# A change to a kernel

A Trainium2 kernel in raw Bass. Each change is traced through the code before it is run; then its result is given, and at the end why.

## The inputs

From the reference program:

~~~python
D_MODEL = 1024
BATCH = 1
SEQ = 256
DEPTH = 2
DEC_BATCH = 8
DEC_SEQ = 8
PAST_LEN = 2048
PAGE_SIZE = 128
POOL_GROUPS = 4
POOL_GROUP_DIM = 128
POOL_WIDTH = POOL_GROUPS * POOL_GROUP_DIM
POOL_WINDOWS = (2, 4, 8, 16)
POOL_BUF = max(POOL_WINDOWS) - 1
POOL_OUT_GROUP = D_MODEL // POOL_GROUPS
CONV_WIDTH = 512
CONV_KERNEL = 31
CONV_BUF = CONV_KERNEL - 1
DN_HEADS = 4
DN_DK = 128
DN_DV = 128
DN_QK = DN_HEADS * DN_DK
DN_V = DN_HEADS * DN_DV
QKV_WIDTH = 2 * DN_QK + DN_V
SHORT_KERNEL = 4
SHORT_BUF = SHORT_KERNEL - 1
CHUNK = 64
N_BRANCH = 3
POOL_OFF = 0
CONV_A_OFF = POOL_OFF + POOL_WIDTH
CONV_B_OFF = CONV_A_OFF + CONV_WIDTH
QKV_OFF = CONV_B_OFF + CONV_WIDTH
Z_OFF = QKV_OFF + QKV_WIDTH
DNA_OFF = Z_OFF + DN_V
DNB_OFF = DNA_OFF + DN_HEADS
GATE_OFF = DNB_OFF + DN_HEADS
IN_COLS = GATE_OFF + N_BRANCH * D_MODEL
D_FF = 2816
N_EXPERTS = 8
TOP_K = 2
D_FF_EXPERT = 1408
N_DENSE = (DEPTH + 1) // 2
N_MOE = DEPTH // 2
DEEPNORM_ALPHA = (2 * DEPTH) ** 0.25
~~~

The reference program's inputs, by name, type and shape:

~~~text
x_prompt: float32 [1, 256, 1024]
x_sample: float32 [8, 8, 1024]
state_pool: float32 [2, 8, 15, 512]
state_conv: float32 [2, 8, 30, 512]
state_qkv_conv: float32 [2, 8, 3, 1536]
state_delta: float32 [2, 8, 4, 128, 128]
w_in: float32 [2, 1024, 6664]
w_pool: float32 [2, 4, 128, 256]
pool_scale: float32 [2, 1024]
w_dw: float32 [2, 31, 512]
b_dw: float32 [2, 512]
conv_ln_g: float32 [2, 512]
conv_ln_b: float32 [2, 512]
w_conv_out: float32 [2, 512, 1024]
w_short: float32 [2, 4, 1536]
a_log: float32 [2, 4]
dt_bias: float32 [2, 4]
dn_norm_g: float32 [2, 128]
w_dn_out: float32 [2, 512, 1024]
w_out: float32 [2, 1024, 1024]
ln1_g: float32 [2, 1024]
ln1_b: float32 [2, 1024]
ffn_wg: float32 [1, 1024, 2816]
ffn_wu: float32 [1, 1024, 2816]
ffn_wd: float32 [1, 2816, 1024]
w_router: float32 [1, 1024, 8]
b_router: float32 [1, 8]
moe_wg: float32 [1, 8, 1024, 1408]
moe_wu: float32 [1, 8, 1024, 1408]
moe_wd: float32 [1, 8, 1408, 1024]
ln2_g: float32 [2, 1024]
ln2_b: float32 [2, 1024]
~~~

## The kernel

This version passes the check below. Parts that the changes do not touch are left out, as marked.

~~~python
import numpy as np
DEPTH, D, SEQ, NSEQ, TS = 2, 1024, 256, 8, 8
T = SEQ + NSEQ * TS
KT = D // 128
H = 4
CK, SK_, PB = 31, 4, 15
CB, SB = CK - 1, SK_ - 1
FT = 11
NE = 8
CAP = 128
ALPHA = (2 * DEPTH) ** 0.25
CHUNK = 64
# ... lines 13 to 30 left out
MG, MU, MD = 8, 8, FT
MN = MG + MU + MD
# ... lines 33 to 35 left out
MPOOL = (3, 6, 9, 12, 19, 22, 25)
PAR = {}
# ... lines 38 to 43 left out
CON = {}
# ... lines 45 to 52 left out
def build(nc, io):
# ... lines 54 to 57 left out
    ALU, ACT, AX = mybir.AluOpType, mybir.ActivationFunctionType, mybir.AxisListType
    ctx = ExitStack()
    with ctx:
# ... lines 61 to 91 left out
        (qxp, qxs, qh, qT, kT, vT, Z, S, oT, tp, ts, TEMP) = lay(
            max(E1, E2), ("qxp", [128, 2, SB + SEQ], f32), ("qxs", [128, 2, NSEQ, SB + TS], f32),
            ("qh", [128, 12, NSEQ, SB], f32),
            ("qT", [128, H, T], f32), ("kT", [128, H, T], f32), ("vT", [128, H, T], f32), ("Z", [128, H, T], f32),
            ("S", [128, H, 128], f32), ("oT", [128, H, T], f32),
            ("tp", [128, 12, SB], f32), ("ts", [128, 12, NSEQ, SB], f32))
# ... lines 98 to 103 left out
        (vblk, _) = lay(E3 - size([1, 2, T]) - 4 * size([1, H, 128]), ("vblk", [64, NSEQ, 128], f32))
        (pw, _) = lay(max(E1, E2), ("pw", [128, 2, PB + SEQ], f32))
# ... lines 106 to 111 left out
        (gexp, _) = lay(HT, ("gexp", [128, NE, 128], f32))
# ... lines 113 to 115 left out
        (yh0, yl0, yh1, rk, rc, _) = lay(ACC + size([128, KT, T]), ("yh0", [128, D], f32r), ("yl0", [128, D], f32r),
                                         ("yh1", [128, D], f32r), ("rk", [128, 5, 3, NE], f32), ("rc", [128, 2, 3, NE, NE], f32))
        (yl1, _) = lay(SQAT, ("yl1", [128, D], f32r))
        assert size([1, D]) <= size([1, KT, NE]) + size([1, NE]) + size([1, 2, T]) + size([1, T])
        yh, yl = (yh0, yh1), (yl0, yl1)
        (sqx, _) = lay(sum(size(s) for s in ([1, NCON], [1, DEPTH, NPAR], [1, KT, T])), ("sqx", [128, KT, T], f32))
        XS = sum(size(s) for s in ([1, NCON], [1, DEPTH, NPAR], [1, KT, T]))
        (xeh, xel, xth, xtl, hTh, hTl, PT, Pm, E7) = lay(
            XS, ("xeh", [128, 2, KT, 2 * CAP], f32r), ("xel", [128, KT, 2 * CAP], f32r),
            ("xth", [128, 3, D], f32r), ("xtl", [128, 3, D], f32r),
            ("hTh", [128, FT, CAP], f32r), ("hTl", [128, FT, CAP], f32r),
            ("PT", [CAP, 2, T], f32r), ("Pm", [128, 2, 3, 2, CAP], f32r))
        assert E7 <= XS + 2 * size([1, KT, T]) + 12 * UNIT * 4
        PS = [ctx.enter_context(nc.psum_tensor(f"ps{i}", [128, 512], f32)) for i in range(8)]
        def sem(name):
            return ctx.enter_context(nc.semaphore(name))
        def C(name, rows=128):
            o, w = CON[name]
            return con[0:rows, o:o + w]
        def ones(rows=128, n=128):
            return C("ones", rows).broadcast_to([rows, n])
        def picked(i):
            o, _ = CON["pick"]
# ... lines 139 to 141 left out
        def P(l, name, i=0):
            o, _ = PAR[name]
            return par[:, l, o + i:o + i + 1]
        def over(ap, n):
            return ap.unsqueeze(1).broadcast_to([ap.shape[0], n, ap.shape[1]])
# ... lines 147 to 153 left out
        hist_zero, vch, ach = sem("hist_zero"), sem("vch"), sem("ach")
# ... lines 155 to 160 left out
        ln_std, ln_norm, aff_done, caff_done = sem("ln_std"), sem("ln_norm"), sem("aff_done"), sem("caff_done")
# ... lines 162 to 173 left out
        f_hhi, f_hlo, acc_init = sem("f_hhi"), sem("f_hlo"), sem("acc_init")
        rt_done, rt_top, rt_exp, gx_made, gb_done, gb_copied = (
            sem("rt_done"), sem("rt_top"), sem("rt_exp"), sem("gx_made"), sem("gb_done"), sem("gb_copied"))
        xsum, asum, fsum, acc_summed = sem("xsum"), sem("asum"), sem("fsum"), sem("acc_summed")
        ab_made, ab_moved, rt_made, rt_moved = sem("ab_made"), sem("ab_moved"), sem("rt_made"), sem("rt_moved")
        pos_done, flag_made, gate_made = sem("pos_done"), sem("flag_made"), sem("gate_made")
        xt_mm, xt_act, xt_dve = sem("xt_mm"), sem("xt_act"), sem("xt_dve")
        m_raw = [sem(f"m_raw{i}") for i in range(MRAW)]
        m_hi, m_lop, m_lod, m_done = sem("m_hi"), sem("m_lop"), sem("m_lod"), sem("m_done")
        m_p, m_pt, m_ptc, m_gs = sem("m_p"), sem("m_pt"), sem("m_ptc"), sem("m_gs")
        m_g, m_xea, m_xev = sem("m_g"), sem("m_xea"), sem("m_xev")
# ... lines 185 to 188 left out
        def rows(t):
            return 128 if t < 2 else 64
        def cols(t):
            return slice(128 * t, 128 * t + rows(t))
# ... lines 193 to 195 left out
        FIRST = [sum(len(groups_of(v)) for v in range(u)) for u in range(NU)]
# ... lines 197 to 199 left out
        def bank_free(eng, l, g):
            n = l * len(GROUPS) + g - 4
            if n >= 0:
                eng.wait_ge(*evicted(*divmod(n, len(GROUPS))))
# ... lines 204 to 244 left out
        def shifts(l, w):
            return 16 * l + 8 * (w - 1)
# ... lines 247 to 252 left out
        def tap_at(l, i, k):
            return (l * (4 - PTAP) + i - PTAP) * CK + k + 1
        def e_range(l):
            return (0, 2) if l == 0 else (2, 2 + NE)
# ... lines 257 to 269 stand in the diff
        STEPS = []
        def whole(u):
            return [("part", (u, p)) for p in range(4)] + [("unit", u)]
        for u in range(N_QKV):
# ... lines 274 to 328 left out
        def _(sp):
# ... lines 330 to 336 left out
            def load_experts(l):
                lo, hi = e_range(l)
                with sp.Fori(lo, hi) as e:
                    for i in range(FU):
                        sp.wait_ge(f_lo, e * FU + (i + 1))
                        k = KT if i < 2 * FT else FT
                        if l == 0:
                            o = i * UNIT if i < 2 * FT else 2 * FT * UNIT + (i - 2 * FT) * FUNIT
                            src = io["w_ffn"][bass.ds(e, 1), :, o:o + k * 128].rearrange("e p n -> p (e n)")
                            dst = fraw[:, i % 5, 0:k * 128]
                        else:
# ... lines 348 to 353 left out
                            dst = fraw[:, i % 5, 0:k * 128].rearrange("p (k n) -> p k n", n=128)
                        sp.dma_start(dst, src).then_inc(fraw_in[i % 5], 16)
            sp.dma_start(X[:, 0:4, :], io["x"][:, 0:4, :]).then_inc(xa_in, 16)
            for l in range(DEPTH):
                load_block(l, 0)
                if l == 0:
                    sp.dma_start(X[:, 4:8, :], io["x"][:, 4:8, :]).then_inc(xb_in, 16)
# ... lines 361 to 365 left out
                if l == 0:
                    for dst, src in ((con[:, :], io["con"]), (wrt[:, :, :], io["w_router"]), (brt[:, :], io["b_router"])):
                        sp.dma_start(dst, src).then_inc(con_in, 16)
                for dst, src in ((wab[:, :, :], io["w_ab"][l]), (cxs[:, :, :, :], io["st_conv"][l]),
                                 (pxs[:, :, :, :], io["st_pool"][l])):
                    sp.dma_start(dst, src).then_inc(state_in, 16)
                for b in range(2, NB):
                    load_block(l, b)
                    if b == (U_G + 20) // 2:
# ... lines 375 to 377 left out
                        for dst, src in ((io["o_conv_p"][l], cxp[:, :, SEQ:]), (io["o_conv_s"][l], cxs[:, :, :, :]),
                                         (io["o_pool_p"][l], pxp[:, :, SEQ:]), (io["o_pool_s"][l], pxs[:, :, :, :]),
                                         (io["o_qkv_p"][l], tp[:, :, :]), (io["o_qkv_s"][l], ts[:, :, :, :])):
                            sp.dma_start(dst, src).then_inc(out_done, 16)
# ... lines 382 to 396 left out
                else:
# ... lines 398 to 404 left out
                    with sp.If(overflow(sp)):
                        sp.wait_ge(m_acc, 4 * NE)
                        load_experts(l)
            for m in range(0, KT, 2):
                sp.wait_ge(aff_done, shifts(DEPTH, 1) - KT + m + 2)
# ... lines 410 to 412 left out
        def _(pool):
# ... lines 414 to 468 left out
        def _(act):
            steps = [0]
            def link(ins):
                steps[0] += 1
                ins.then_inc(ach, 1)
                act.wait_ge(ach, steps[0])
# ... lines 475 to 483 left out
            def unit(l, u):
# ... lines 485 to 487 left out
                bank = gbank(l, FIRST[u])
# ... lines 489 to 538 left out
            def tap(l, i, k):
# ... lines 540 to 545 left out
                dst = cacc[:, i, :] if k == 0 else G[:, 20 + n % 4, :]
# ... lines 547 to 557 left out
            def qact(l, i):
                dst = (qT, kT, vT)[i // 4][:, i % 4, :]
# ... lines 560 to 586 left out
            def ln(l, w):
# ... lines 588 to 599 left out
                if (l, w) == (DEPTH - 1, 2):
                    for m in range(k):
                        act.wait_ge(ln_norm, n0 + m + 1)
                        act.activation(X[:, m, :], X[:, m, :], ACT.Identity, bias=P(l, "ln2_b", m)).then_inc(aff_done, 1)
# ... lines 604 to 630 left out
            def dsplit(l):
                act.wait_ge(unit_done, l * NU + U_YP)
                for i in range(4):
                    act.wait_ge(d_made, l * 8 + 2 * i + 2)
                    act.activation(Xh[:, 4 + i, :], dif[:, i, :], ACT.Copy).then_inc(split_hi, 1)
            def csplit(l):
                for m in range(4):
                    act.wait_ge(csilu, l * 4 + m + 1)
                    act.activation(Xh[:, m, :], cacc[:, m, :], ACT.Copy, scale=0.5).then_inc(split_hi, 1)
            def delta(l, t, name):
# ... lines 641 to 653 left out
                elif name == "cv":
                    act.activation(std[:, :], b[:, 0:T], ACT.Sqrt, scale=1.0 / 512, bias=1e-5).then_inc(inc, 1)
                elif name == "rs":
                    act.activation(std[0:8, :], b[0:8, 0:T], ACT.Sqrt, scale=1.0 / 128, bias=1e-6).then_inc(inc, 1)
# ... lines 658 to 668 left out
                elif name == "NT":
                    act.activation(NT[0:r, :, 0:r], b4[0:r], ACT.Copy).then_inc(inc, 1)
                elif name == "u":
                    if t < 2:
                        act.activation(uu[:, :, :], b4, ACT.Copy).then_inc(inc, 1)
                    else:
                        act.activation(uu[:, :, 0:r], b4, ACT.Copy).then_inc(inc, 1)
                elif name == "w":
                    act.activation(wT[:, :, 0:r], b4, ACT.Copy).then_inc(inc, 1)
                elif name == "v":
                    act.activation(vn[0:r, :, :], b[0:r, :].rearrange("p (h n) -> p h n", h=H), ACT.Copy).then_inc(inc, 1)
# ... lines 680 to 691 left out
            def rms(l, h):
                act.wait_ge(o_made, l * 4 + h + 1)
                act.activation(Xh[:, 4 + h, :], oT[:, h, :], ACT.Copy).then_inc(split_hi, 1)
            def mix(l, m):
                act.wait_ge(mix_done, l * 8 + m + 1)
                act.activation(Mh[:, m, :], G[:, m, :], ACT.Copy).then_inc(split_hi, 1)
            def fhead(e, i):
# ... lines 699 to 701 left out
                act.activation(fh[:, i % 3, 0:w], fraw[:, i % 5, 0:w], ACT.Copy).then_inc(f_hi, 1)
            def ffn(l):
                lo, hi = e_range(l)
                def hhead(e, j):
# ... lines 706 to 709 left out
                    act.activation(Hh[:, j, :], hf[:, j % 2, :], ACT.Copy).then_inc(f_hhi, 1)
# ... lines 711 to 724 left out
                    fhead(lo, 0)
                    fhead(lo, 1)
                with act.Fori(lo, hi - 1) as e:
                    one(e)
# ... lines 729 to 737 stand in the diff
                        act.wait_ge(gb_done, 2 * t + half + 1)
                        act.activation(gbc[:, 4 * half:4 * half + 4, cols(t)],
                                       PS[6 + half][:, :].rearrange("p (e n) -> p e n", e=4)[:, :, 0:rows(t)], ACT.Copy)\
                            .then_inc(gb_copied, 1)
            def mhead(n):
                w = mwidth(n % MN)
                act.wait_ge(*m_loaded(n))
                if n >= MS:
                    act.wait_ge(m_done, n - MS + 1)
# ... lines 747 to 753 stand in the diff
                mhead(2)
# ... lines 755 to 765 stand in the diff
                    act.activation(dst, PS[(7, 6, 0, 1)[n]][:, :].rearrange("p (k n) -> p k n", k=2), ACT.Copy)\
                        .then_inc(m_xea, 1)
                def y_head(e):
                    act.wait_ge(m_done, (e + 1) * MN)
                    if e >= 2:
                        act.wait_ge(m_sc, 8 * (e // 2))
                    for c in range(2):
                        act.activation(yh[e % 2][:, 512 * c:512 * c + 512], PS[6 + c][:, :], ACT.Copy, scale=gslot[:, e:e + 1])\
                            .then_inc(m_yhi, 1)
                for n in range(MT):
                    e, i = divmod(n, MN)
                    if i == 0 and e:
# ... lines 778 to 789 stand in the diff
                        act.wait_ge(m_pt, e // 2 + 1)
                        for j in range(2):
                            act.activation(PT[:, j, :], PS[3 + j][:, 0:T], ACT.Copy).then_inc(m_ptc, 1)
                    if i == MG + MU - 1:
                        if e < NE - 2:
                            gathered(e, 0)
                        for c in range(3):
                            k = min(4, FT - 4 * c)
                            act.wait_ge(m_t, e * 3 + (c + 1))
                            act.activation(hTh[:, 4 * c:4 * c + k, :],
                                           PS[3 + c][:, 0:128 * k].rearrange("p (k n) -> p k n", k=k), ACT.Copy)\
                                .then_inc(m_thi, 1)
                        if e < NE - 2:
                            gathered(e, 2)
                y_head(NE - 1)
            for m in range(KT):
                if m % 4 == 0:
                    act.wait_ge(xa_in if m < 4 else xb_in, 16)
                act.activation(Xh[:, m, :], X[:, m, :], ACT.Copy).then_inc(split_hi, 1)
                if m % 4 == 3:
                    head(m // 4)
            for l in range(DEPTH):
# ... lines 812 to 835 left out
                        rms(l, x)
                    elif kind == "mix":
                        mix(l, x)
# ... lines 839 to 845 stand in the diff
                        for m in range(KT):
                            act.activation(Xh[:, m, :], X[:, m, :], ACT.Copy).then_inc(split_hi, 1)
                        gates_everywhere()
# ... lines 849 to 851 left out
        def _(pe):
# ... lines 853 to 856 left out
            def part(l, u, p):
# ... lines 858 to 862 left out
                if u < U_YP or u >= U_WO:
# ... lines 864 to 866 left out
                    for k in (2 * p, 2 * p + 1):
                        if u == 0:
                            pe.wait_ge(split_lo, x_split(l) - KT + k + 1)
# ... lines 870 to 902 left out
            def eight(w, bank, x_ready, made):
                for k in range(KT):
                    if x_ready:
                        pe.wait_ge(aff_done, x_ready + k + 1)
                    ins = pe.matmul(bank[0:8, 0:T], w[:, k, :], X[:, k, :], start=(k == 0), stop=(k == KT - 1))
                ins.then_inc(made, 1)
            def by_token(bank, done):
                for t in range(3):
                    ins = pe.transpose(bank[0:rows(t), 8 * t:8 * t + 8], std[0:8, cols(t)], C("ident", 8)[:, 0:8])
                ins.then_inc(done, 1)
# ... lines 913 to 919 left out
            def ln(l, w):
                k, n0 = 8, ln_at(l, w)
                if w == 1:
                    pe.wait_ge(*read(l, 2, "s31"))
                    pe.wait_ge(xsum, (l + 1) * (KT - 1))
# ... lines 925 to 927 left out
                pe.matmul(PS[6][:, 0:T], ones(), rstd[:, :], start=True, stop=True).then_inc(ln_sum, 1)
# ... lines 929 to 932 left out
            def delta(l, t, name):
# ... lines 934 to 1025 left out
                elif name in ("o0", "o1"):
# ... lines 1027 to 1031 left out
                    for h in heads:
                        ins = pe.matmul(out4(h, 128, 64), vn[q, h, :], aT[q, h, q], start=False, stop=(h == H - 1),
                                        skip_group_check=True)
# ... lines 1035 to 1047 left out
                elif name == "v":
                    pe.wait_ge(*read(l, t, "p"))
                    for h in heads:
                        ins = pe.transpose(out4(h, r, 128), uu[:, h, 0:r], C("ident"))
# ... lines 1052 to 1054 left out
                        ins = pe.matmul(out4(h, 128, 64), vn[0:64, h, :], aT[0:64, h, 0:64], start=True, stop=True)
                else:
                    h, half = int(name[1]), int(name[2])
                    if half == 0:
# ... lines 1059 to 1076 stand in the diff
                    for e in range(NE):
                        if e % 4 == 0 and t:
                            pe.wait_ge(gb_copied, 2 * t + e // 4 - 1)
                        ins = pe.matmul(PS[6 + e // 4][:, 128 * (e % 4):128 * (e % 4) + rows(t)], gexp[0:rows(t), e, :],
                                        C("ident", rows(t))[:, 0:rows(t)], start=True, stop=True)
# ... lines 1082 to 1096 stand in the diff
                        for t in range(3):
                            ins = pe.matmul(bank[:, 256 * k:256 * k + 256], src[0:rows(t), t, f:f + 128],
                                            Pm[0:rows(t), pair % 2, t, :, :].rearrange("p a n -> p (a n)"),
                                            start=(t == 0), stop=(t == 2))
                    ins.then_inc(m_g, 1)
                def gather_next(e, n):
                    gather(PS[(7, 6, 0, 1)[n]], xtl if e % 2 else xth, e // 2 + 1, n)
                def slots(e):
                    if e:
                        pe.wait_ge(m_tlo, 3 * e)
                    pe.wait_ge(m_p, e + 2)
# ... lines 1108 to 1121 left out
                def scatter(pair, m):
# ... lines 1123 to 1127 left out
                    c = slice(128 * m, 128 * m + 128)
# ... lines 1129 to 1133 left out
                def wide(n, banks, w, xh, xl, first, last):
                    pe.wait_ge(*m_rest(n))
                    for c in range(len(banks)):
                        v = min(512, w - 512 * c)
                        o = banks[c][:, 0:v]
                        s = slice(512 * c, 512 * c + v)
                        pe.matmul(o, xl, mh[:, n % MS, s], start=first, stop=False)
# ... lines 1141 to 1155 stand in the diff
                        pe.wait_ge(m_silu, e * 3)
# ... lines 1157 to 1169 stand in the diff
                                slots(e)
                        if k >= SCAT and e and e % 2 == 0:
                            scatter(e // 2 - 1, k - SCAT)
                    for k in range(SCAT, MU):
                        wide(e * MN + MG + k, PS[3:6], FUNIT, *fed(k), False, k == MU - 1)
                    if e < NE - 2:
                        pe.wait_ge(m_p, 2 * (e // 2) + 4)
# ... lines 1177 to 1186 left out
                    if e < NE - 2:
# ... lines 1188 to 1190 left out
                        pe.wait_ge(m_xea, XA0 + 2 * e + 1)
                        pe.wait_ge(m_xev, XV0 + 2 * e + 1)
# ... lines 1193 to 1251 left out
        def _(dve):
# ... lines 1253 to 1257 left out
            def link(ins):
                dve.wait_ge(vch, step(ins))
            def seqs(ap):
                return ap.rearrange("p (b t) -> p b t", b=NSEQ)
            def qconv(l, i):
                dst = (qT, kT, vT)[i // 4][:, i % 4, :]
# ... lines 1264 to 1281 left out
            def qact(l, i):
                dst = (qT, kT, vT)[i // 4][:, i % 4, :]
# ... lines 1284 to 1287 left out
            def glu(l, i):
# ... lines 1289 to 1291 left out
                dve.scalar_tensor_tensor(out=cxs[:, i, :, CB:], in0=seqs(std[:, SEQ:T]), scalar=1.0,
                                         in1=cxs[:, i, :, CB:], op0=ALU.add, op1=ALU.mult).then_inc(glu_done, 1)
            def z_silu(l, i):
                dve.wait_ge(*evicted(l, U_Z + i))
                dve.scalar_tensor_tensor(out=Z[:, i, :], in0=sq[:, i % 2, :], scalar=1.0, in1=Z[:, i, :],
                                         op0=ALU.add, op1=ALU.mult).then_inc(z_done, 1)
            def ab_part(l):
                a = PAR["dt"][0]
                dve.wait_ge(ab_copied, l + 1)
                dve.tensor_tensor(tmp3[:, 0, :, :], ab[:, :, 0:4], over(par[:, l, a:a + 4], 3), ALU.add).then_inc(ab_dve, 1)
# ... lines 1302 to 1399 left out
            def acc_start(l):
                dve.wait_ge(aff_done, shifts(l, 2))
                dve.tensor_scalar(acc[:, :, :], X[:, :, :], ALPHA, None, ALU.mult).then_inc(acc_init, 1)
# ... lines 1403 to 1426 left out
            def delta(l, t, name):
# ... lines 1428 to 1440 left out
                if name[0] == "n":
                    i = int(name[1])
                    dst = (qT if i < 4 else kT)[:, i % 4, :]
# ... lines 1444 to 1487 left out
                elif name == "A":
                    link(dve.tensor_tensor(decT[0:r, :, 0:r], decT[0:r, :, 0:r], over(C("cum_" + p, r), H), ALU.mult))
                    dve.wait_ge(*read(l, 0, "n3"))
                    dst = eg[:, :, :] if t < 2 else wT[:, :, 64:128]
# ... lines 1492 to 1496 left out
                    link(dve.tensor_tensor(XX[0:r, :, 0:r], XX[0:r, :, 0:r], over(C("ident", r)[:, 0:r], H), ALU.add))
                    dve.wait_ge(*read(l, t, "NT"))
                    link(dve.tensor_tensor(YY[0:r, :, 0:r], NT[0:r, :, 0:r], lev(0, "lev0t"), ALU.mult))
                    dve.tensor_tensor(YY[0:r, :, 0:r], YY[0:r, :, 0:r], over(C("ident", r)[:, 0:r], H), ALU.add)\
# ... lines 1501 to 1503 left out
                elif name[0] in "xy":
# ... lines 1505 to 1510 left out
                    dve.tensor_tensor(m[0:r, :, 0:r], m[0:r, :, 0:r], b4[0:r], ALU.add).then_inc(inc, 1)
                elif name in ("p0", "p1"):
                    q = slice(64 * int(name[1]), 64 * int(name[1]) + 64)
                    dve.wait_ge(*read(l, t, "u"))
                    dve.tensor_tensor(vn[q, :, :], uu[q, :, :], b4[q], ALU.subtract).then_inc(inc, 1)
# ... lines 1516 to 1522 left out
                elif name == "p":
# ... lines 1524 to 1527 left out
                    dve.tensor_tensor(at[0], at[0], both[:, :, :, 0, :], ALU.subtract).then_inc(inc, 1)
                elif name == "o":
                    dve.wait_ge(*read(l, t, "p"))
                    dve.tensor_tensor(oT[:, :, cols(t)], oT[:, :, cols(t)], b4, ALU.add).then_inc(inc, 1)
                elif name == "v":
                    dve.wait_ge(*read(l, t, "v"))
                elif name[0] == "s":
                    h, half = int(name[1]), int(name[2])
# ... lines 1536 to 1551 left out
            def wrest(n):
# ... lines 1553 to 1557 left out
                dve.tensor_tensor(Wl[:, n % 3, :], raw[:, b % 3, u % 2, :],
                                  Wh[:, n % 3, :].bitcast(f32), ALU.subtract).then_inc(w_lo, 1)
            def part(l, u, p):
# ... lines 1561 to 1564 left out
                for m in (2 * p, 2 * p + 1):
                    dve.wait_ge(*evicted(l, FIRST[U_YP] + m))
                    dve.scalar_tensor_tensor(out=G[:, m, :], in0=G[:, m, :], scalar=1.0, in1=yb[:, m % 2, :],
                                             op0=ALU.add, op1=ALU.mult).then_inc(yp_done, 1)
            def branch(l, u, gate0, last_branch):
# ... lines 1570 to 1572 left out
                for i in range(2):
                    g = FIRST[u] + i
                    m = 2 * (u - (U_YD if last_branch else U_YC)) + i
                    dve.scalar_tensor_tensor(out=tt[:, i, :], in0=G[:, gate0 + m, :], scalar=1.0, in1=gbank(l, g)[:, 0:T],
                                             op0=ALU.add, op1=ALU.mult).then_inc(evict_dve, 1)
# ... lines 1578 to 1583 left out
            def mix(l, m):
                dve.wait_ge(split_hi, split(l, "m", m))
                dve.tensor_tensor(Ml[:, m, :], G[:, m, :], Mh[:, m, :].bitcast(f32), ALU.subtract).then_inc(split_lo, 1)
            def unit(l, u):
# ... lines 1588 to 1593 left out
                elif u >= U_WO:
                    m = u - U_WO
                    dve.wait_ge(unit_done, l * NU + u + 1)
                    dve.scalar_tensor_tensor(out=X[:, m, :], in0=X[:, m, :], scalar=2 * ALPHA, in1=gbank(l, FIRST[u])[:, 0:T],
                                             op0=ALU.mult, op1=ALU.add).then_inc(evict_dve, 1)
            def ffn(l):
                lo, hi = e_range(l)
                def rest(e, j):
                    dve.wait_ge(f_hhi, e * FT + (j + 1))
                    dve.tensor_tensor(Hl[:, j, :], hf[:, j % 2, :], Hh[:, j, :].bitcast(f32), ALU.subtract).then_inc(f_hlo, 1)
                dve.wait_ge(acc_init, 1 if l == 0 else 3)
                with dve.Fori(lo, hi) as e:
# ... lines 1606 to 1619 left out
                    for m in range(8):
                        dve.wait_ge(f_done, e * FU + (3 + 2 * FT + m + 1))
                        dve.wait_ge(f_dev, e * 8 + (m + 1))
                        dve.tensor_tensor(acc[:, m, :], acc[:, m, :], PS[(2 * FT + m) % 6][:, 0:T], ALU.add).then_inc(f_dev, 1)
                dve.wait_ge(f_dev, 8 + 8 * hi)
# ... lines 1625 to 1636 stand in the diff
                dve.tensor_tensor(rc[:, 0], lj, le, ALU.is_gt)
                link(dve.tensor_tensor(rc[:, 1], lj, le, ALU.is_equal))
                link(dve.tensor_tensor(rc[:, 1], rc[:, 1], first, ALU.mult))
                link(dve.tensor_tensor(rc[:, 0], rc[:, 0], rc[:, 1], ALU.add))
                link(dve.tensor_reduce(cnt, rc[:, 0], AX.X, ALU.add))
                dve.tensor_scalar(cnt, cnt, 1.5, None, ALU.is_lt).then_inc(gx_made, 1)
                link(dve.tensor_reduce(mx, lg, AX.X, ALU.max))
                dve.tensor_tensor(ex, lg, mx.broadcast_to([128, 3, NE]), ALU.subtract).then_inc(rt_top, 1)
            def gate_weights():
                ex, cnt, den = rk[:, 2], rk[:, 3], rk[:, 4, :, 0:1]
                dve.wait_ge(rt_exp, 1)
                dve.wait_ge(gx_made, 1)
                link(dve.tensor_tensor(ex, ex, cnt, ALU.mult))
                link(dve.tensor_reduce(den, ex, AX.X, ALU.add))
                link(dve.reciprocal(den, den))
                ins = dve.tensor_tensor(gate[:, :, 0:NE], ex, den.broadcast_to([128, 3, NE]), ALU.mult)
                ins.then_inc(gate_made, 1)
                dve.wait_ge(gate_made, 1)
            def gates_everywhere():
                for t in range(3):
                    if t:
                        dve.wait_ge(gb_done, 2 * t)
                    dve.tensor_copy(gexp[:, :, :], along(gate[:, t, 0:NE], 128)).then_inc(gx_made, 1)
            def mlo(n):
                if pooled(n):
                    return
                w = mwidth(n % MN)
                dve.wait_ge(m_hi, n + 1)
# ... lines 1665 to 1685 stand in the diff
                    dve.tensor_copy(dst, PS[(7, 6, 0, 1)[n]][:, :].rearrange("p (k n) -> p k n", k=2)).then_inc(m_xev, 1)
                def y_rest(e):
                    for c in range(2):
                        dve.wait_ge(m_yhi, 2 * e + c + 1)
                        s = slice(512 * c, 512 * c + 512)
                        dve.scalar_tensor_tensor(out=yl[e % 2][:, s], in0=PS[6 + c][:, :], scalar=gslot[:, e:e + 1],
                                                 in1=yh[e % 2][:, s].bitcast(f32), op0=ALU.mult, op1=ALU.subtract).then_inc(m_ylo, 1)
                def add(pair, m):
# ... lines 1694 to 1725 stand in the diff
                        for c in range(3):
                            w = min(512, FUNIT - 512 * c)
                            s = slice(512 * c, 512 * c + w)
                            dve.tensor_tensor(sg1[:, s], sg1[:, s], PS[3 + c][:, 0:w], ALU.mult).then_inc(m_h, 1)
                        if e < NE - 2:
                            gathered(e, 1)
                        for c in range(3):
                            k = min(4, FT - 4 * c)
                            dve.wait_ge(m_thi, e * 3 + (c + 1))
                            dve.tensor_tensor(hTl[:, 4 * c:4 * c + k, :],
                                              PS[3 + c][:, 0:128 * k].rearrange("p (k n) -> p k n", k=k),
                                              hTh[:, 4 * c:4 * c + k, :].bitcast(f32), ALU.subtract).then_inc(m_tlo, 1)
# ... lines 1738 to 1742 left out
                dve.wait_ge(m_acc, 4 * NE)
            for m in range(KT):
                dve.wait_ge(split_hi, m + 1)
                dve.tensor_tensor(Xl[:, m, :], X[:, m, :], Xh[:, m, :].bitcast(f32), ALU.subtract).then_inc(split_lo, 1)
# ... lines 1747 to 1749 left out
            for l in range(DEPTH):
# ... lines 1751 to 1794 left out
                else:
                    router(l)
                    experts(l)
                    with dve.If(overflow(dve)):
                        dve.wait_ge(asum, 2 * (KT - 1))
# ... lines 1800 to 1808 left out
def _constants():
    i, j = np.arange(128)[:, None], np.arange(128)[None, :]
    out = np.zeros((128, NCON), np.float32)
    def put(name, a):
        o, w = CON[name]
        out[:a.shape[0], o:o + w] = a.reshape(a.shape[0], w)
    put("ident", (i == j).astype(np.float32))
    put("ones", np.ones((128, 1), np.float32))
    put("pick", np.tile((np.arange(15) == 7).astype(np.float32), (128, 1)))
    for p, n, c in (("p", 128, CHUNK), ("s", 64, TS)):
        a, b = i[:n], j[:, :n]
        same = a // c == b // c
        put("cum_" + p, (same & (a <= b)).astype(np.float32))
        put("blk_" + p, same.astype(np.float32))
        put("strict_" + p, (same & (a > b)).astype(np.float32))
        put("ind_" + p, (a // c == np.arange(8)[None]).astype(np.float32))
    lev = [((i >> (s + 1)) == (j >> (s + 1))) & ((i >> s) & 1 == 1) & ((j >> s) & 1 == 0) for s in range(6)]
    put("lev", np.stack(lev, 1).astype(np.float32))
# ... lines 1827 to 1833 stand in the diff
    return np.moveaxis(a.reshape(a.shape[:-1] + (-1, 128)), -1, 0)
def kernel(**inputs):
    import concourse.bacc as bacc
    from concourse import mybir
    from concourse.bass_utils import run_bass_kernel_spmd
    a = {k: np.asarray(v) for k, v in inputs.items()}
# ... lines 1840 to 1843 left out
    x = np.concatenate([a["x_prompt"][0], a["x_sample"].reshape(-1, D)], 0)
# ... lines 1845 to 1908 left out
~~~

## The check

Each version is built for the chip and then run in the instruction-level simulator with its race detector on. The run must end, and the outputs must be finite and agree with the reference within bounds. A version can fail by a data race, a semaphore race, a deadlock, NaN or inf, wrong values, a read of memory that it has not written, or a refusal by the build. The simulator fills memory that was never written with NaN and refuses most reads of bytes that still belong to an earlier tile.

## Change 1, to the kernel above

~~~diff
--- before.py
+++ after.py
@@ -257,13 +257,13 @@
         def mwidth(i):
             return FUNIT if i < MG + MU else D
         def pooled(n):
-            return n % MN in MPOOL
+            return n % MN in MPOOL or n < 3
         def m_rest(n):
             mine = pooled(n)
             return (m_lop if mine else m_lod), sum(pooled(v) == mine for v in range(n + 1))
         def m_loaded(n):
             return m_raw[n % MRAW], (n // MRAW + 1) * 16
-        XA0, XV0 = 6, 2
+        XA0, XV0 = 4, 4
         def overflow(eng):
             eng.wait_ge(flag_made, 1)
             return eng.value_load(flag[0:1, 0:1], min_val=0, max_val=1) > 0
@@ -729,9 +729,6 @@
                     fhead(e + 1, 0)
                     fhead(e + 1, 1)
                 one(hi - 1)
-            def router(l):
-                act.wait_ge(rt_made, 1)
-                act.activation(std[0:8, :], PS[6][0:8, 0:T], ACT.Copy).then_inc(rt_moved, 1)
             def gates_everywhere():
                 for t in range(3):
                     for half in range(2):
@@ -747,7 +744,7 @@
                 act.activation(mh[:, n % MS, 0:w], mraw[:, n % MRAW, 0:w], ACT.Copy).then_inc(m_hi, 1)
             def experts():
                 for q in range(6):
-                    t, half = divmod(q, 2)
+                    half, t = divmod(q, 3)
                     act.wait_ge(xt_mm, q + 1)
                     act.activation(xth[0:rows(t), t, 512 * half:512 * half + 512], PS[q][0:rows(t), :], ACT.Copy)\
                         .then_inc(xt_act, 1)
@@ -755,11 +752,13 @@
                 act.wait_ge(rt_top, 1)
                 act.activation(rk[:, 2], rk[:, 2], ACT.Exp).then_inc(rt_exp, 1)
                 mhead(3)
-                for n in range(6):
-                    act.wait_ge(m_g, n + 1)
-                    dst = xeh[:, 0, 2 * n:2 * n + 2, :] if n < 4 else xel[:, 2 * n - 8:2 * n - 6, :]
-                    act.activation(dst, PS[(7, 6, 0, 1, 2, 3)[n]][:, :].rearrange("p (k n) -> p k n", k=2), ACT.Copy)\
+                def gathered_first(n):
+                    act.wait_ge(m_g, 2 * n + 1)
+                    act.activation(xeh[:, 0, 2 * n:2 * n + 2, :],
+                                   PS[7 if n % 2 == 0 else 5][:, :].rearrange("p (k n) -> p k n", k=2), ACT.Copy)\
                         .then_inc(m_xea, 1)
+                gathered_first(0)
+                gathered_first(1)
                 def gathered(e, n):
                     act.wait_ge(m_g, 8 + 4 * e + n + 1)
                     dst = xel[:, 2 * n:2 * n + 2, :] if e % 2 else xeh[:, (e // 2 + 1) % 2, 2 * n:2 * n + 2, :]
@@ -778,12 +777,14 @@
                         y_head(e - 1)
                     if n and n + 3 < MT:
                         mhead(n + 3)
+                    if n in (1, 2):
+                        gathered_first(n + 1)
                     if i == MG - 1:
                         act.wait_ge(m_done, e * MN + MG)
                         for c in range(3):
                             w = min(512, FUNIT - 512 * c)
                             act.activation(sg1[:, 512 * c:512 * c + w], PS[c][:, 0:w], ACT.Silu).then_inc(m_silu, 1)
-                    if i == 4 and e % 2 == 0:
+                    if i == (4 if e else 6) and e % 2 == 0:
                         act.wait_ge(m_gs, e // 2 + 1)
                         act.activation(gslot[:, e:e + 2], PS[3][:, 0:2], ACT.Copy).then_inc(m_ptc, 1)
                     if i == 4 and e % 2:
@@ -839,7 +840,6 @@
                 if l == 0:
                     ffn(l)
                 else:
-                    router(l)
                     experts()
                     with act.If(overflow(act)):
                         act.wait_ge(m_acc, 4 * NE)
@@ -1059,18 +1059,22 @@
                         pe.wait_ge(vblk_made, l * 4 + h + 1)
                     ins = pe.matmul(b[:, :], kd[0:64, h, :], vblk[:, 4 * half:4 * half + 4, :], start=True, stop=True)
                 ins.then_inc(dmm, 1)
+            def keep_busy(bank, n):
+                for _ in range(n):
+                    pe.matmul(bank[:, 0:T], C("ident"), con[:, 0:T], start=True, stop=True)
             def router(l):
-                eight(wrt, PS[6], shifts(l, 2) - KT, rt_made)
-                for q in range(6):
-                    t, half = divmod(q, 2)
-                    for k in range(4):
-                        ins = pe.transpose(PS[q][0:rows(t), 128 * k:128 * k + 128], X[:, 4 * half + k, cols(t)], C("ident"))
-                    ins.then_inc(xt_mm, 1)
-                    if q == 1:
-                        router_tokens()
-            def router_tokens():
-                pe.wait_ge(rt_moved, 1)
-                by_token(PS[7], rt_done)
+                for k in range(KT):
+                    pe.wait_ge(aff_done, shifts(l, 2) - KT + k + 1)
+                    for t in range(3):
+                        ins = pe.matmul(PS[7][0:rows(t), 8 * t:8 * t + 8], X[:, k, cols(t)], wrt[:, k, :],
+                                        start=(k == 0 and t == 0), stop=(k == KT - 1), skip_group_check=True)
+                    if k == KT - 1:
+                        ins.then_inc(rt_done, 1)
+                    for t in range(3):
+                        ins = pe.transpose(PS[3 * (k // 4) + t][0:rows(t), 128 * (k % 4):128 * (k % 4) + 128], X[:, k, cols(t)],
+                                           C("ident"))
+                        if k % 4 == 3:
+                            ins.then_inc(xt_mm, 1)
             def gates_everywhere():
                 for t in range(3):
                     pe.wait_ge(gx_made, t + 2)
@@ -1082,15 +1086,19 @@
                         if e % 4 == 3:
                             ins.then_inc(gb_done, 1)
             def experts():
+                keep_busy(PS[6], 4)
                 pe.wait_ge(gx_made, 1)
                 for t in range(3):
                     for s in range(t + 1):
-                        pe.matmul(PS[7][0:rows(t), 8 * t:8 * t + 8],
-                                  C("upto", rows(s))[:, 0:rows(t)] if s == t else ones(rows(s), rows(t)),
-                                  rk[0:rows(s), 3, s, :], start=(s == 0), stop=(s == t))
+                        ins = pe.matmul(PS[7][0:rows(t), 8 * t:8 * t + 8],
+                                        C("upto", rows(s))[:, 0:rows(t)] if s == t else ones(rows(s), rows(t)),
+                                        rk[0:rows(s), 3, s, :], start=(s == 0), stop=(s == t))
+                ins.then_inc(pos_done, 1)
                 for s in range(3):
-                    ins = pe.matmul(PS[7][:, 32:40], ones(rows(s)), rk[0:rows(s), 3, s, :], start=(s == 0), stop=(s == 2))
+                    ins = pe.matmul(PS[6][:, 0:8], ones(rows(s)), rk[0:rows(s), 3, s, :], start=(s == 0), stop=(s == 2))
                 ins.then_inc(pos_done, 1)
+                pe.wait_ge(xt_dve, 3)
+                keep_busy(PS[0], 4)
                 def gather(bank, src, pair, n):
                     for k in range(2):
                         f = 256 * n + 128 * k
@@ -1141,15 +1149,26 @@
                         pe.matmul(o, xh, ml[:, n % MS, s], start=False, stop=False)
                         ins = pe.matmul(o, xh, mh[:, n % MS, s], start=False, stop=last)
                     ins.then_inc(m_done, 1)
-                pe.wait_ge(m_p, 2)
-                pe.wait_ge(xt_act, 6)
-                for n in range(8):
-                    if n >= 2:
-                        pe.wait_ge(xt_dve, n - 1 if n < 4 else 6)
-                    gather(PS[(7, 6, 0, 1, 2, 3, 4, 5)[n]], xth if n < 4 else xtl, 0, n % 4)
+                def gather_first(n):
+                    if n == 0:
+                        pe.wait_ge(m_p, 2)
+                        pe.wait_ge(xt_act, 3)
+                    elif n == 1:
+                        pe.wait_ge(xt_act, 6)
+                        pe.wait_ge(xt_dve, 6)
+                    else:
+                        pe.wait_ge(m_xea, n - 1)
+                        pe.wait_ge(m_xev, n - 1)
+                    gather(PS[7 if n % 2 == 0 else 5], xth, 0, n)
+                    if n == 0:
+                        pe.wait_ge(xt_dve, 3)
+                        pe.wait_ge(flag_made, 1)
+                    gather(PS[6 if n % 2 == 0 else 4], xtl, 0, n)
+                gather_first(0)
+                gather_first(1)
                 for e in range(NE):
                     h = slice(CAP * (e % 2), CAP * (e % 2) + CAP)
-                    if e <= NE - 2:
+                    if 1 <= e <= NE - 2:
                         pe.wait_ge(m_xea, XA0 + 2 * e)
                         pe.wait_ge(m_xev, XV0 + 2 * e)
                     if e:
@@ -1157,13 +1176,18 @@
                     def fed(k):
                         return xeh[:, e // 2 % 2, k, h], xel[:, k, h]
                     for k in range(8 + SCAT):
+                        if not e and k < MG and k % 2 == 0:
+                            pe.wait_ge(m_xea, k // 2 + 1)
+                            pe.wait_ge(m_xev, k // 2 + 1)
                         if k < MG:
                             wide(e * MN + k, PS[0:3], FUNIT, *fed(k), k == 0, k == MG - 1)
                         else:
                             if k == MG:
                                 pe.wait_ge(m_ptc, 3 * (e // 2) + (3 if e % 2 else 1))
                             wide(e * MN + k, PS[3:6], FUNIT, *fed(k - MG), k == MG, False)
-                        if k == 2:
+                        if not e and k < 2:
+                            gather_first(k + 2)
+                        if k == (2 if e else 5):
                             if e % 2:
                                 places_turned(e)
                             else:
@@ -1625,12 +1649,10 @@
             def router(l):
                 lg, mx, ex, cnt = rk[:, 0], rk[:, 1, :, 0:1], rk[:, 2], rk[:, 3]
                 link(dve.memset(rk[:, :, :, :], 0.0))
-                mlo(0)
-                mlo(1)
+                dve.memset(posm[:, :, :], 0.0)
                 dve.wait_ge(rt_done, 1)
-                for t in range(3):
-                    ins = dve.tensor_tensor(lg[0:rows(t), t, :], PS[7][0:rows(t), 8 * t:8 * t + 8], brt[0:rows(t), :], ALU.add)
-                link(ins)
+                dve.tensor_tensor(lg[:, 0:2, :], PS[7][:, 0:16].rearrange("p (t e) -> p t e", t=2), over(brt[:, :], 2), ALU.add)
+                link(dve.tensor_tensor(lg[0:64, 2, :], PS[7][0:64, 16:24], brt[0:64, :], ALU.add))
                 le = lg.unsqueeze(3).broadcast_to([128, 3, NE, NE])
                 lj = lg.unsqueeze(2).broadcast_to([128, 3, NE, NE])
                 first = C("before").rearrange("p (e j) -> p e j", e=NE).unsqueeze(1).broadcast_to([128, 3, NE, NE])
@@ -1665,21 +1687,24 @@
                 dve.tensor_tensor(ml[:, n % MS, 0:w], mraw[:, n % MRAW, 0:w],
                                   mh[:, n % MS, 0:w].bitcast(f32), ALU.subtract).then_inc(m_lod, 1)
             def experts(l):
-                mlo(2)
+                def x_rest(half):
+                    for t in range(3):
+                        q = 3 * half + t
+                        s = slice(512 * half, 512 * half + 512)
+                        dve.wait_ge(xt_act, q + 1)
+                        dve.tensor_tensor(xtl[0:rows(t), t, s], PS[q][0:rows(t), :], xth[0:rows(t), t, s].bitcast(f32),
+                                          ALU.subtract).then_inc(xt_dve, 1)
+                x_rest(0)
                 dve.wait_ge(pos_done, 1)
-                dve.memset(gate[:, :, NE:], 0.0)
-                link(dve.memset(posm[:, :, :], -1.0))
-                for t in range(3):
-                    r = rows(t)
-                    link(dve.tensor_tensor(posm[0:r, t, 0:NE], PS[7][0:r, 8 * t:8 * t + 8], rk[0:r, 3, t, :], ALU.mult))
-                    link(dve.tensor_scalar(posm[0:r, t, 0:NE], posm[0:r, t, 0:NE], 1.0, None, ALU.subtract))
-                link(dve.tensor_reduce(rk[:, 1, 0, 0:1], PS[7][:, 32:40], AX.X, ALU.max))
-                dve.tensor_scalar(flag[:, :], rk[:, 1, 0, 0:1], CAP + 0.5, None, ALU.is_gt).then_inc(flag_made, 1)
+                dve.tensor_tensor(posm[:, 0:2, 0:NE], PS[7][:, 0:16].rearrange("p (t e) -> p t e", t=2), rk[:, 3, 0:2, :], ALU.mult)
+                link(dve.tensor_tensor(posm[0:64, 2, 0:NE], PS[7][0:64, 16:24], rk[0:64, 3, 2, :], ALU.mult))
                 def places(e):
-                    for t in range(3):
-                        ins = dve.tensor_scalar(Pm[:, e // 2 % 2, t, e % 2, :], C("slot"), posm[:, t, e:e + 1], None,
-                                                ALU.is_equal)
-                    ins.then_inc(m_p, 1)
+                    for t, n, r in ((0, 2, 128), (2, 1, 64)):
+                        ins = dve.tensor_tensor(
+                            Pm[0:r, e // 2 % 2, t:t + n, :, :],
+                            C("slot", r).unsqueeze(1).unsqueeze(1).broadcast_to([r, n, 2, CAP]),
+                            posm[0:r, t:t + n, e:e + 2].unsqueeze(3).broadcast_to([r, n, 2, CAP]), ALU.is_equal)
+                    ins.then_inc(m_p, 2)
                 def gathered(e, n):
                     dve.wait_ge(m_g, 8 + 4 * e + n + 1)
                     dst = xel[:, 2 * n:2 * n + 2, :] if e % 2 else xeh[:, (e // 2 + 1) % 2, 2 * n:2 * n + 2, :]
@@ -1694,32 +1719,35 @@
                     dve.wait_ge(m_sc, 8 * pair + m + 1)
                     dve.tensor_tensor(acc[:, m, :], acc[:, m, :], PS[6 + m % 2][:, 0:T], ALU.add).then_inc(m_acc, 1)
                 places(0)
-                places(1)
-                for q in range(6):
-                    t, half = divmod(q, 2)
-                    s = slice(512 * half, 512 * half + 512)
-                    dve.wait_ge(xt_act, q + 1)
-                    dve.tensor_tensor(xtl[0:rows(t), t, s], PS[q][0:rows(t), :], xth[0:rows(t), t, s].bitcast(f32),
-                                      ALU.subtract).then_inc(xt_dve, 1)
-                gate_weights()
-                for n in (6, 7):
-                    dve.wait_ge(m_g, n + 1)
-                    dve.tensor_copy(xel[:, 2 * n - 8:2 * n - 6, :], PS[n - 2][:, :].rearrange("p (k n) -> p k n", k=2))\
-                        .then_inc(m_xev, 1)
-                acc_start(l)
-                dve.wait_ge(acc_init, 2)
+                dve.wait_ge(pos_done, 2)
+                link(dve.tensor_reduce(rk[:, 1, 0, 0:1], PS[6][:, 0:8], AX.X, ALU.max))
+                dve.tensor_scalar(flag[:, :], rk[:, 1, 0, 0:1], CAP + 0.5, None, ALU.is_gt).then_inc(flag_made, 1)
+                x_rest(1)
+                def gathered_first(n):
+                    dve.wait_ge(m_g, 2 * n + 2)
+                    dve.tensor_copy(xel[:, 2 * n:2 * n + 2, :],
+                                    PS[6 if n % 2 == 0 else 4][:, :].rearrange("p (k n) -> p k n", k=2)).then_inc(m_xev, 1)
+                gathered_first(0)
+                gathered_first(1)
                 for n in range(MT):
                     e, i = divmod(n, MN)
                     if i == 0 and e:
                         y_rest(e - 1)
                     if n + 3 < MT:
                         mlo(n + 3)
+                    if n in (1, 2):
+                        gathered_first(n + 1)
+                    if n == 2:
+                        gate_weights()
+                    if n == 7:
+                        acc_start(l)
+                        dve.wait_ge(acc_init, 2)
                     if SCAT <= i < SCAT + 8 and e and e % 2 == 0:
                         add(e // 2 - 1, i - SCAT)
-                    if i in (5, 7) and e % 2 == 0 and e < NE - 2:
+                    if i == 5 and e % 2 == 0 and e < NE - 2:
                         if e:
                             dve.wait_ge(m_pt, e // 2)
-                        places(e + 2 + (i - 5) // 2)
+                        places(e + 2)
                     if i == MG + MU - 1:
                         dve.wait_ge(m_silu, e * 3 + 3)
                         dve.wait_ge(m_done, e * MN + MG + MU)
@@ -1827,7 +1855,7 @@
     put("lev0t", lev[0].T.astype(np.float32))
     put("invcnt", np.tile(np.concatenate([1.0 / np.minimum(np.arange(16) + 1, w) for w in WINDOWS]).astype(np.float32), (128, 1)))
     put("upto", (i <= j).astype(np.float32))
-    put("slot", np.tile(np.arange(128, dtype=np.float32), (128, 1)))
+    put("slot", np.tile(np.arange(1, 129, dtype=np.float32), (128, 1)))
     put("before", np.tile((np.arange(NE)[None, :] < np.arange(NE)[:, None]).astype(np.float32).ravel(), (128, 1)))
     return out
 def _tiles(a):
~~~

### Trace

1. Hunks in order.
   - `pooled` adds `n < 3`; `XA0, XV0` go from 6, 2 to 4, 4.
   - ACT `router` goes (`rt_made`, `rt_moved`, `std`, PS[6]). The `xth` loop becomes half-major over PS[0..5].
   - ACT's first gathers become `gathered_first` (PS[7], PS[5] to `xeh`), two before the loop and two at n = 1, 2. The `gslot` copy for e = 0 moves to i = 6.
   - PE router writes logits by token into PS[7] and interleaves the transposes. `keep_busy` is new. Counts go to PS[7], totals to PS[6], `pos_done` to 2.
   - PE `gather_first` uses banks 7/6 and 5/4; `slots(0)` moves to k = 5.
   - DVE: `posm` memset 0 moves up, two wide `lg` adds, `x_rest`, paired `places`, later `gate_weights` and `acc_start`. The memset of `gate[:, :, NE:]` goes.
   - The constant `slot` becomes 1..128.

2. `pooled`. Work on n = 0, 1, 2 moves from DVE to the pool engine. `m_rest(n)` counts with the same predicate: n = 0, 1, 2, 3 give `m_lop` 1, 2, 3, 4, and n = 4, 5 give `m_lod` 1, 2. DVE's `mlo` returns on `if pooled(n)`, and its loop begins at `mlo(3)`, also pooled. The pool body is left out; it already served n = 3. The counts close.

3. PE router accumulation. Only k = 0, t = 0 has `start`. Does t = 1 accumulate on stale data? The Trainium skill's PSUM page says a first matmul clears the bits of the whole 2 KiB bank over the quadrants it writes. t = 0 writes 128 partitions, so all four quadrants clear. Columns 8:16 and 16:24 then overwrite at k = 0 and add for k = 1..7. The interleaved transposes target PS[0..5] and leave PS[7]'s bits alone. `rt_done` sits on the last logit matmul.

4. Bank freedom while LN finishes. Logits start once `aff_done` reaches 17 (16 + 8 - 8 + 0 + 1), while chunks 1..7 may still be in normalisation. The old code wrote PS[6] at that moment. PS[7] is now written there instead, and PS[0..2] take transposes early. The printed LN sum uses `PS[6][:, 0:T]`; other LN lines are left out. The last W_O results in the group banks are evicted into X before LN can run. No printed reader of PS[7] remains.

5. Transposes. PS[3*(k//4)+t] receives `xt_mm` at k = 3 for q = 0, 1, 2 and at k = 7 for q = 3, 4, 5. ACT's `half, t = divmod(q, 3)` and DVE's `q = 3 * half + t` name the same bank and the same 512 columns. This closes.

6. Router on DVE. `lg[:, 0:2, :]` adds PS[7][:, 0:16] as [128,2,8] to `over(brt, 2)`, of equal shape with one PSUM input. The second add is linked, and that wait also covers the earlier `posm` memset in DVE's strict FIFO. Unused rows of t = 2 hold the zeros of the `rk` memset.

7. Counts. `keep_busy(PS[6], 4)` follows all eight `aff_done` waits; `con[:, 0:T]` comes from a constant array that starts as `np.zeros`. PE waits `gx_made` 1, after DVE's reads of the logits, before reusing PS[7]. DVE reads PS[7] after `pos_done` 1 while PE writes PS[6]: different banks. The PS[6] reduce waits `pos_done` 2. `keep_busy(PS[0], 4)` waits `xt_dve` 3, and DVE had waited `xt_act` first, so both readers of PS[0] are done.

8. Slot numbering. `posm` is inclusive count times selection: 0 when unselected, 1.. when selected. `slot` holds 1..128, so 0 never matches and the first token takes slot 0. This equals the old count minus 1 against 0..127.

9. `places`. Out, in0 and in1 are all [r, n, 2, 128], three free dims, the same rank as the passing `rc` operations. `Pm` for t = 2 is written on 64 rows only; `gather` reads `Pm[0:rows(t)...]`. Increments: places(0), (2), (4), (6) give `m_p` 2, 4, 6, 8. `slots(e)` for even e needs e + 2: 2, 4, 6, 8. `2 * (e // 2) + 4` needs 4, 6, 8. All are met. Overwriting Pm[0] in places(4) waits `m_pt` 1, after pair 0's turn on PE.

10. First gathers, by hand.
    - n = 0: PS[7] waits `m_p` 2 (DVE has read the counts) and `xt_act` 3; PS[6] waits `xt_dve` 3 and `flag_made`. Features 0:256 lie in half 0.
    - n = 1: PS[5], PS[4] wait `xt_act` 6 and `xt_dve` 6.
    - n = 2: reuses 7/6 after `m_xea` 1 and `m_xev` 1. n = 3: reuses 5/4 after 2 and 2.
    - `m_g` runs 1..8: ACT waits 2n+1, DVE 2n+2. Later gathers use 8+4e+n+1.
    - Final `m_xea` and `m_xev` are 4 and 4, matching XA0, XV0; for e = 1 the waits are 6 and 6, after the two copies each engine makes in e = 0.

11. Is there a deadlock in e = 0? PE runs wide(0), gather 2, wide(1), gather 3, wide(2). ACT at n = 1 runs mhead(4), whose `m_done` wait (were MS four) needs only wide(0), then the copy at `m_g` 5. At n = 2 mhead(5) needs wide(1), then `m_g` 7. DVE's mlo(4) and mlo(5) wait `m_hi` 5 and 6. PE's waits at k = 2, 4, 6 ask 2, 3, 4. No cycle appears. wide(8) writes PS[4] and PS[5] after 4 and 4 were seen at k = 6.

12. `slots(0)` at k = 5 writes the PS[3] that ACT copies at i = 6. PS[3]'s old readers finished by `xt_dve` 6. ACT's mhead(9) at n = 6 would need wide(5), which precedes `slots`. PE at k = 8 waits `m_ptc` 1, given at n = 6. This closes for deadlock.

13. Is `gate` ready for `slots(0)`? DVE runs mlo(5), gathered_first(3), then `gate_weights`. PE at k = 5 is only sure of mlo(5), so the printed waits do not order the gate. The rest of `slots` is left out. `gate_made` is a separate semaphore, which suggests a waiter there beyond DVE's own.

14. `gate[:, :, NE:]` loses its only printed writer. Does a matmul read a padded column? e is at most 6 and `gslot[:, e:e + 2]` needs columns 6 and 7. A read of e+1:e+3 would reach column 8, but those lines are left out. No printed line reads it: `gates_everywhere` and `gate_weights` use 0:NE. The point stays open and unproven.

15. `acc_start` at n = 7 precedes the first `add`, at e = 2, on the same engine, and waits `acc_init` 2. X is still intact. `rt_made` and `rt_moved` have no printed waiter left.

16. Weighing. The printed counts, banks and loops agree. The riskiest new accesses are the bank-reusing gathers, closed by `pe.wait_ge(m_xea, n - 1)` and `pe.wait_ge(m_xev, n - 1)`. What remains rests on unprinted lines: the gate's order at `slots(0)` (a race) and the unwritten pad (an unwritten read). The forecast is a pass.

Verdict before the run: it passes the check (chance of passing: 69 in 100).

### Result

The version passed the check. It also gave the right result on a Trainium2 chip.

## Why change 1 passed

A near version failed with a data race:

~~~text
PsumBankConflict: PSUM bank conflict (core 0): DVE READ(ps6) and the earlier PE WRITE(ps6) both use PSUM bank 6, partitions 0-31, and nothing orders them: the earlier instruction is PE instruction #5790 and engine DVE is only synchronized with PE instructions through #5786.
Prior Instruction I-11902 :  PE Matmult out=[dt.float32@ps6_set+64:[[512, 128], [1, 320]]] in=[dt.float32@con_49_set:[[2016, 128], [1, 320]], dt.float32@con_49_set:[[2016, 128], [1, 128]]] start_tensor_calc=True stop_tensor_calc=True tile_size=(128, 128) tile_position=(0, 0) 
[cut]
~~~

From that version to this one:

~~~diff
--- before.py
+++ after.py
@@ -730,6 +730,4 @@
                     fhead(e + 1, 1)
                 one(hi - 1)
-            def router(l):
-                pass
             def gates_everywhere():
                 for t in range(3):
@@ -843,5 +841,4 @@
                     ffn(l)
                 else:
-                    router(l)
                     experts()
                     with act.If(overflow(act)):
@@ -1063,7 +1060,7 @@
                     ins = pe.matmul(b[:, :], kd[0:64, h, :], vblk[:, 4 * half:4 * half + 4, :], start=True, stop=True)
                 ins.then_inc(dmm, 1)
-            def keep_busy(n):
+            def keep_busy(bank, n):
                 for _ in range(n):
-                    pe.matmul(PS[6][:, 64:64 + T], C("ident"), con[:, 0:T], start=True, stop=True)
+                    pe.matmul(bank[:, 0:T], C("ident"), con[:, 0:T], start=True, stop=True)
             def router(l):
                 for k in range(KT):
@@ -1090,5 +1087,5 @@
                             ins.then_inc(gb_done, 1)
             def experts():
-                keep_busy(4)
+                keep_busy(PS[6], 4)
                 pe.wait_ge(gx_made, 1)
                 for t in range(3):
@@ -1101,5 +1098,6 @@
                     ins = pe.matmul(PS[6][:, 0:8], ones(rows(s)), rk[0:rows(s), 3, s, :], start=(s == 0), stop=(s == 2))
                 ins.then_inc(pos_done, 1)
-                keep_busy(4)
+                pe.wait_ge(xt_dve, 3)
+                keep_busy(PS[0], 4)
                 def gather(bank, src, pair, n):
                     for k in range(2):
~~~

The place that could most easily have broken is the filler after the totals. PE writes `PS[6][:, 0:8]` and raises `pos_done` to 2. DVE waits `pos_done` 2 and then reduces that same slice. PE work issued after that increment has no order against the reduce unless another wait gives one.

The near version put four filler matmuls there with `keep_busy(4)`, into `PS[6][:, 64:64 + T]`. Its message shows a PE write at `ps6_set+64`, 320 columns wide, with two slices of con as operands, 320 and 128 columns wide, against a DVE read of ps6. DVE is synchronized through #5786 and the write is #5790. The four-instruction gap fits the four fillers after the totals' last matmul. The reader is not printed in full; it is likely the `tensor_reduce`.

The columns are disjoint, but the Trainium skill's PSUM page says to guard by bank and quadrant, not by address. Message and page agree.

The passing version writes `keep_busy(PS[0], 4)` after `pe.wait_ge(xt_dve, 3)`. By then DVE's `x_rest(0)`, which follows ACT through `xt_act`, has finished with PS[0]. That wait closes no cycle in the printed code: `x_rest(0)` waits for ACT's first three `xth` copies, and these wait for transposes that PE issued earlier, in `router`. The next new PE write to PS[6], in `gather_first(0)`, waits `flag_made`, which follows the linked reduce.

The trace in hindsight. The forecast was right. Step 7 decided it: it placed the PS[6] reduce after `pos_done` 2 and the later filler in PS[0] after `xt_dve` 3. Step 10 closed the next PS[6] write with `flag_made`. Step 16 ranked the reused gather banks as riskiest; the near run broke at the filler that step 7 had closed.



Step 2 rested on the left-out pool body, step 11 on an assumed MS, and steps 4, 12, 13 and 14 partly on left-out lines. The pass settles the doubts of steps 13 and 14 for the checker: no race on `gate` and no unwritten pad was reported. Which left-out line orders `gate` is not printed.

To carry over. When filler matmuls are added behind a semaphore increment, check which engine that increment lets into the filler's PSUM bank; disjoint columns of one bank and quadrant still conflict, so unless another wait orders the filler and the reader, the filler needs a bank whose readers have been waited for.
